# A change to a kernel

A Trainium2 kernel in raw Bass. Each change is traced through the code before it is run; then its result is given, and at the end why.

## The inputs

From the reference program:

~~~python
D_MODEL = 1024
BATCH = 1
SEQ = 128
DEPTH = 2
DEC_BATCH = 1
DEC_SEQ = 256
PAST_LEN = 128
GRID_W = 64
ROPE_BASE = 10000.0
EPS = 1e-6
Q_BLOCK = 128
N_ATTN = (DEPTH + 1) // 2
N_SSD = DEPTH // 2
A_HEADS = 4
A_DQK = 64
A_DV = 2 * A_DQK
A_QK_W = A_HEADS * 2 * A_DQK
A_V_W = A_HEADS * A_DV
B_HEADS = 4
B_NOPE = 128
B_ROPE = 64
B_DQK = B_NOPE + B_ROPE
B_DV = 128
B_Q_LORA = 384
B_KV_LORA = 256
ATTN_SPLITS = (A_QK_W, 2 * A_QK_W, 2 * A_QK_W + A_V_W, 2 * A_QK_W + A_V_W + B_Q_LORA,
               2 * A_QK_W + A_V_W + B_Q_LORA + B_KV_LORA)
ATTN_IN = 2 * A_QK_W + A_V_W + B_Q_LORA + B_KV_LORA + B_ROPE
ATTN_OUT = A_HEADS * A_DV + B_HEADS * B_DV
SSD_DI = 2 * D_MODEL
SSD_P = 64
SSD_H = SSD_DI // SSD_P
SSD_N = 128
SSD_G = 4
SSD_CONV = 3
SSD_CHUNK = 128
SSD_CONV_DIM = SSD_DI + 2 * SSD_G * SSD_N
SSD_IN = SSD_DI + SSD_CONV_DIM + 2 * SSD_H
SSD_SPLITS = (SSD_DI, SSD_DI + SSD_CONV_DIM)
XBC_SPLITS = (SSD_DI, SSD_DI + SSD_G * SSD_N)
N_EXPERTS = 16
TOP_K = 2
~~~

## The kernel

This version passes the check below. Parts that the changes do not touch are left out, as marked.

~~~python
from contextlib import ExitStack
import numpy as np
import concourse.bass as bass
from concourse import mybir
F32 = mybir.dt.float32
F32R = mybir.dt.float32r
ALU = mybir.AluOpType
ACT = mybir.ActivationFunctionType
AX = mybir.AxisListType
P = 128
D = 1024
KC = D // P
NPROMPT = 128
NLAT = 256
NTOK = NPROMPT + NLAT
TILES = NTOK // P
# ... lines 17 to 33 left out
SSD_G = 4
XCH = 16
PIECE = 2048
RAW = 3
SPL = 3
JOB_BANKS = 6
CORE_BANKS = 5
O_BANK = 5
MOD_BANK = 7
# ... lines 43 to 49 stand in the diff
TURN_BANK = 6
MOD_SETS = 6 * D // PIECE
MOD_PIECES = KC
MOD_GROUPS = PIECE // 512
MOD_W = 2 * PIECE // P
D_EXP = 256
PER_GRP = NEXP // NGRP
# ... lines 57 to 61 left out
UNIT = PIECE // 2
UP_PARTS, DOWN_PARTS = KC * 2 * D_EXP // UNIT, 2 * D // UNIT
def expert_order():
    def up(i):
        return [f"u{i}_{part}" for part in range(UP_PARTS)]
    def down(i):
        return [f"d{i}_{part}" for part in range(DOWN_PARTS)]
# ... lines 69 to 71 left out
SLOTS = 2 * RAW
# ... lines 73 to 113 left out
def plan_jobs():
# ... lines 115 to 118 left out
    for u in range(len(UNITS) + 2):
        if u < len(UNITS):
            names += [f"S{u}_0", f"S{u}_1"] if UNITS[u][0] == "A" else [f"S{u}_0"]
        if turned_at(u) is not None:
            names.append(f"turn{turned_at(u)}")
        if u >= 2:
            names.append(f"W{u - 2}")
        if 0 <= u - SUM_AT < HEADS:
            names.append(f"N_o{u - SUM_AT}")
# ... lines 128 to 134 left out
    def moe(layer):
        tok = numbered(f"tok{layer}_", 2 * TILES)
        shu = numbered(f"shu{layer}_", 4)
        add([f"norm{2 * layer + 1}", f"router{layer}"] + tok[:2] + [f"scores{layer}"] + tok[2:] +
            shu[:1] + [f"rank{layer}"] + shu[1:2] + [f"first{layer}"] + shu[2:3] + [f"place{layer}"] + shu[3:] +
            numbered(f"shd{layer}_", KC))
        add(numbered(f"comb{layer}_", KC))
# ... lines 142 to 145 left out
    def turned(hg):
        return ([f"bt{hg // 2}", f"cb{hg // 2}"] if hg % 2 == 0 else []) + [f"xt{hg}_0", f"xt{hg}_1"]
    def states(hg):
        return [f"st{hg}_0", f"st{hg}_1"]
    add(turned(0) + [f"z{XCH - 2}", f"z{XCH - 1}"] + states(0))
    for hg in range(2 * SSD_G):
        more = hg + 1 < 2 * SSD_G
        add([f"y{hg}_0"] + (turned(hg + 1) if more else []) + [f"y{hg}_1", f"y{hg}_2"] +
            (states(hg + 1) if more else []))
    add(numbered("N_y", SSD_G) + numbered("so", KC))
# ... lines 156 to 159 left out
    for n in range(at):
        b = turn % (CORE_BANKS if n in core else JOB_BANKS)
        where.append((b, uses[b]))
# ... lines 163 to 165 left out
JOB, BANK_OF = plan_jobs()
def plan_stream():
    last = {}
    stream = [("mod", (0, 0, m)) for m in range(RAW)]
# ... lines 170 to 173 left out
    for i, (kind, name, job) in enumerate(early):
        stream.append((kind, name))
        if 0 <= i - 2 < LATE_EARLY:
            stream.append(("mod", (0, 1, i - 2)))
        last[name] = JOB[job]
    stream += [("mod", (0, 1, i)) for i in range(LATE_EARLY, MOD_PIECES)]
    for i in range(4):
        stream.append(("split", f"wo{i}"))
# ... lines 182 to 189 left out
    for name, job in ssd:
        stream.append(("split", name))
# ... lines 192 to 194 left out
STREAM, LAST_JOB, LOOP_AT = plan_stream()
SPLITS = [name for kind, name in STREAM if kind == "split"]
SPLIT_NO = {name: i for i, name in enumerate(SPLITS)}
AT = {name: i for i, (kind, name) in enumerate(STREAM)}
CORE_MODS = [piece for pieces in PIECES_AT for piece in pieces]
CORE_SLOTS = (0, 3, 1, 4, 2, 5)
FIRST_MODS = [(0, 0, m) for m in range(RAW, MOD_PIECES)]
FIRST_SLOTS = (0, 3, 1, 4, 2)
# ... lines 203 to 209 stand in the diff
        if i < len(FIRST_SLOTS):
            slot = FIRST_SLOTS[i]
        else:
# ... lines 213 to 224 left out
def build(nc, inp, out):
    ctx = ExitStack()
    with ctx:
        base = 16512
        class Map:
            def __init__(self, at, end=229344):
                self.at, self.end = at, end
            def put(self, name, shape, dt=F32):
                t = nc.alloc_sbuf_tensor_at(name, [P] + shape, dt, offset=self.at)
# ... lines 234 to 237 left out
        raw = m.put("raw", [RAW, PIECE])
        whi = m.put("whi", [SPL, PIECE], F32R)
        wlo = m.put("wlo", [SPL, PIECE], F32R)
        modw = nc.alloc_sbuf_tensor_at("modw", [P, MOD_SLOTS, PIECE], F32, offset=base + RAW * PIECE * 4)
# ... lines 242 to 288 left out
        shared = nc.alloc_sbuf_tensor_at("shared", [P, 3, PIECE], F32, offset=low)
        raw_more = nc.alloc_sbuf_tensor_at("raw_more", [P, RAW, PIECE], F32, offset=low)
# ... lines 291 to 298 left out
        h_blk = nc.alloc_sbuf_tensor_at("h_blk", [P, MAX_BLOCKS * D], F32, offset=h_at)
        y_tok = nc.alloc_sbuf_tensor_at("y_tok", [P, TILES * D], F32, offset=h_at)
# ... lines 301 to 331 left out
        dts_at = mz.at
        dts = mz.put("dts", [8, TILES * 64])
# ... lines 334 to 340 left out
        s1a = mk.put("s1a", [512])
        s1b = nc.alloc_sbuf_tensor_at("s1b", [P, 512], F32, offset=dts_at + TILES * 64 * 4)
        s1 = (s1a, s1b)
# ... lines 344 to 350 stand in the diff
        xtok = mh.put("xtok", [2, TILES, 256])
        btok = mh.put("btok", [TILES, P])
        dskip.append(mh.put("dskip3", [P]))
# ... lines 354 to 357 left out
        def sq_slot(phase, kc):
            return kc if kc < SQS else kc - SQS + phase % 2
        def sq_base(phase):
            return sum(KC - 1 - p % 2 for p in range(phase))
        bank = [ctx.enter_context(nc.psum_tensor(f"bank{i}", [P, 512], F32)) for i in range(8)]
        cbm = [bank[CBM_BANK + dr][:, 0:NTOK].rearrange("p (t l) -> p t l", t=TILES) for dr in range(2)]
        acs_at = [bank[CBM_BANK][:, NTOK:NTOK + 64], bank[CBM_BANK][:, NTOK + 64:], bank[CBM_BANK + 1][:, NTOK:NTOK + 64]]
        dec_at = [bank[CBM_BANK + 1][:, NTOK + 64 + 32 * dr:NTOK + 96 + 32 * dr] for dr in range(2)]
        acs_dram = nc.dram_tensor("acs_rows", [64, NTOK], F32).ap()
        h_dram = [nc.dram_tensor(f"h_rows{layer}", [NTOK, D], F32).ap() for layer in range(DEPTH)]
        y_dram = [nc.dram_tensor(f"y_rows{layer}", [MAX_BLOCKS * P, D], F32).ap() for layer in range(DEPTH)]
        def sem(name):
            return ctx.enter_context(nc.semaphore(name))
        raw_in = [sem(f"raw_in{i}") for i in range(RAW)]
        mod_in = [sem(f"mod_in{i}") for i in range(MOD_SLOTS)]
        hi_done, lo_done, mod_used = sem("hi_done"), sem("lo_done"), sem("mod_used")
        jobs_done = sem("jobs_done")
        bank_taken = [sem(f"bank_taken{i}") for i in range(JOB_BANKS)]
        tables_in, x_in, katt_in, cache_in, kssd_in = (
            sem("tables_in"), sem("x_in"), sem("katt_in"), sem("cache_in"), sem("kssd_in"))
        silc_ready = sem("silc_ready")
        vec_in, first_low, first_pool = sem("vec_in"), sem("first_low"), sem("first_pool")
        modrow_ready, mod_turned, mod_ready = sem("modrow_ready"), sem("mod_turned"), sem("mod_ready")
        cos_done = sem("cos_done")
        xr_ready, shared_in = sem("xr_ready"), [sem(f"shared_in{i}") for i in range(3)]
        sq_ready, sq_used, h_ready, hhi_ready, hlo_ready = (
            sem("sq_ready"), sem("sq_used"), sem("h_ready"), sem("hhi_ready"), sem("hlo_ready"))
        dve_step = sem("dve_step")
        lam_in, first_by_dve, lam_exp = sem("lam_in"), sem("first_by_dve"), sem("lam_exp")
        asq_ready, rms_ready, roped = sem("asq_ready"), sem("rms_ready"), sem("roped")
        nmax_ready, w_ready = sem("nmax_ready"), sem("w_ready")
        o_done, o_taken, osq_ready, o_normed, ohi_ready, olo_ready = (
            sem("o_done"), sem("o_taken"), sem("osq_ready"), sem("o_normed"), sem("ohi_ready"), sem("olo_ready"))
        groups_ready, place_ready, kmoe_in, gain_ready = (
            sem("groups_ready"), sem("place_ready"), sem("kmoe_in"), sem("gain_ready"))
        class LoopSems:
            def __init__(self, layer):
                def own(name):
                    return sem(f"{name}_{layer}")
                self.e_in = [own(f"e_in{i}") for i in range(RAW_SLOTS)]
                self.e_lo = own("e_lo")
                self.e_used = own("e_used")
                self.e_hi = own("e_hi")
                self.next_in = own("next_in")
                self.perm_done, self.blk_hi_ready, self.blk_lo_ready = (
                    own("perm_done"), own("blk_hi_ready"), own("blk_lo_ready"))
                self.gate_ready, self.silu_ready, self.hid_ready = (
                    own("gate_ready"), own("silu_ready"), own("hid_ready"))
                self.turned, self.ht_hi_ready, self.ht_lo_ready = (
                    own("turned"), own("ht_hi_ready"), own("ht_lo_ready"))
                self.y_ready, self.y_out = own("y_ready"), own("y_out")
        loop_sems = [LoopSems(layer) for layer in range(DEPTH)]
        rows_out, tok_out, lists_ready, h0_in, h_in, pool_step = (
            sem("rows_out"), sem("tok_out"), sem("lists_ready"), sem("h0_in"), sem("h_in"), sem("pool_step"))
        y_in = sem("y_in")
# ... lines 413 to 417 left out
        dt_by_dve, dt_by_act, dt_ready, acs_out, rowb_in = (
            sem("dt_by_dve"), sem("dt_by_act"), sem("dt_ready"), sem("acs_out"),
            [sem(f"rowb_in{i}") for i in range(ROWS)])
        pads_ready, conv_ready, conv_out = sem("pads_ready"), sem("conv_ready"), sem("conv_out")
# ... lines 422 to 433 stand in the diff
        def k(name, i=0, n=None):
            a, b = KONST[name]
            return kon[:, a + i:(a + i + n if n else b)]
# ... lines 437 to 445 left out
        def finished(eng, job):
            eng.wait_ge(jobs_done, job + 1)
        def taken(eng, job):
            b, before = BANK_OF[job]
            eng.wait_ge(bank_taken[b], before + 1)
# ... lines 451 to 453 left out
        def raw_unit(j):
            slot = j % RAW_SLOTS
            return unit(raw if slot < SLOTS else raw_more, slot)
        def bk(job):
            return bank[BANK_OF[job][0]]
        def took(ins, job):
            ins.then_inc(bank_taken[BANK_OF[job][0]], 1)
        def piece(t, name):
            return t[:, SPLIT_NO[name] % SPL, :]
        block = ctx.enter_context(nc.Block())
        @block.sync
        def _(sp):
            def load(pos):
                if pos >= RAW:
                    kind, name = STREAM[pos - RAW]
                    if kind == "mod":
                        sp.wait_ge(mod_used, MOD_NO[name] + 1)
                    elif kind == "split":
                        sp.wait_ge(lo_done, SPLIT_NO[name] + 1)
                    else:
                        finished(sp, LAST_JOB[name])
                sp.dma_start(raw[:, pos % RAW, :], inp["stream"][pos]).then_inc(raw_in[pos % RAW], 16)
            def moe(layer):
# ... lines 477 to 480 left out
                for t in range(TILES):
                    for i in (2 * t, 2 * t + 1):
                        taken(sp, JOB[f"tok{layer}_{i}"])
                    sp.dma_start(h_dram[layer][t * P:(t + 1) * P, :], h_tok[:, t, :]).then_inc(tok_out, 16)
                sp.wait_ge(groups_ready, layer + 1)
                sp.wait_ge(lo_done, SPLIT_NO["sow7" if layer else "wo3"] + 1)
                sp.sem_inc(ls.e_lo, RAW_SLOTS)
                count = block_count(sp)
                with sp.Fori(0, count) as it:
                    grp = sp.value_load(blk_grp[0:1, bass.ds(it, 1)], min_val=0, max_val=NGRP - 1)
                    for j in range(GRP_UNITS):
                        if j == GRP_UNITS // 2:
# ... lines 493 to 496 left out
                            sp.dma_start(h_next[:, :].unsqueeze(1), h_blk3[:, bass.ds(following, 1), :]).then_inc(ls.next_in, 16)
                        if j == SLOTS + 2:
                            finished(sp, JOB[f"shu{layer}_1"])
# ... lines 500 to 507 left out
            for pos in range(RAW):
                load(pos)
# ... lines 510 to 512 left out
            for pos in range(RAW, AT["wo0"]):
                load(pos)
            for i, name in enumerate(CORE_MODS):
# ... lines 516 to 522 left out
                if i == len(CORE_MODS) - WO_KEPT:
                    for pos in range(AT["wo0"], AT["wo0"] + RAW):
                        load(pos)
                sp.dma_start(modw[:, slot, :], inp["wide_mods"][len(FIRST_MODS) + i]).then_inc(mod_in[slot], 16)
            for pos in range(AT["wo0"] + RAW, LOOP_AT[0]):
                load(pos)
            moe(0)
            for pos in range(LOOP_AT[0], AT["sow3"]):
                load(pos)
            def fetch_rows(n):
                hg, t = n // TILES, n % TILES
                for dr in range(2):
                    r = dr * 32 + 4 * hg
                    sp.dma_start(rowb[:, n % ROWS, dr, :].rearrange("p (h l) -> p h l", h=4),
                                 acs_dram[r:r + 4, t * P:(t + 1) * P].partition_broadcast(P)).then_inc(
                        rowb_in[n % ROWS], 16)
            def fetch_state(hg):
                if hg >= 2:
                    finished(sp, JOB[f"y{hg - 2}_2"])
# ... lines 542 to 549 left out
            for n in range(TILES * 2 * SSD_G):
                hg, t = divmod(n, TILES)
                if n >= 2:
                    finished(sp, JOB[f"y{(n - 2) // TILES}_{(n - 2) % TILES}"])
                if n + 2 < TILES * 2 * SSD_G:
                    fetch_rows(n + 2)
                if t == 1:
                    taken(sp, JOB[f"st{hg}_0"])
                    for dr in range(2):
                        sp.dma_start(out["new_s"][:, dr, hg * 256:(hg + 1) * 256],
                                     pf[:, dr * 256:(dr + 1) * 256]).then_inc(pf_out, 16)
                    if hg + 1 < 2 * SSD_G:
# ... lines 562 to 567 stand in the diff
            for kc in range(KC):
                taken(sp, JOB[f"comb1_{kc}"])
                sp.dma_start(out["yT"][:, kc, :], x[:, kc, :]).then_inc(stores, 16)
            sp.wait_ge(stores, 16 * (KC + 4))
        @block.gpsimd
        def _(pool):
            def low_step(q, i):
                w = slice(i * PIECE // LOW_STEPS, (i + 1) * PIECE // LOW_STEPS)
                pos = AT[SPLITS[q]]
                if i == 0:
                    pool.wait_ge(hi_done, q + 1)
                ins = pool.tensor_tensor(wlo[:, q % SPL, w], raw[:, pos % RAW, w], whi[:, q % SPL, w].bitcast(F32),
                                         ALU.subtract)
                if i == LOW_STEPS - 1:
                    ins.then_inc(lo_done, 1)
# ... lines 583 to 604 left out
            pos0 = AT["bqc01"]
            pool.wait_ge(raw_in[pos0 % RAW], 16 * (pos0 // RAW + 1))
            pool.wait_ge(mod_used, 5)
            pool.tensor_copy(whi[:, 0, UNIT:], raw[:, pos0 % RAW, UNIT:]).then_inc(first_pool, 1)
# ... lines 609 to 611 left out
            for i in range(2):
                part = slice(UNIT + 512 * i, UNIT + 512 * (i + 1))
                ins = pool.tensor_tensor(wlo[:, 0, part], raw[:, pos0 % RAW, part], whi[:, 0, part].bitcast(F32),
                                         ALU.subtract)
            ins.then_inc(lo_done, 1)
            pool.wait_ge(hlo_ready, KC)
            def low_to(name):
                while nlow[0] <= SPLIT_NO[name]:
# ... lines 620 to 627 left out
            cos2 = ka("cos").unsqueeze(1).to_broadcast([P, 2, NLAT])
# ... lines 629 to 642 left out
            pool.wait_ge(lo_done, SPLIT_NO["wo1"])
            nlow[0] = SPLIT_NO["wo1"]
            low_to("wo3")
            moe(0)
            low_to("sow0")
            taken(pool, JOB[f"comb0_{KC - 1}"])
            fill_results(1)
            wdt3 = dts[:, 4, :].rearrange("p (t d) -> p t d", t=TILES)
            def weighted_x(hg, half):
                if half == 0:
                    taken(pool, JOB[f"xt{hg}_1"])
                    if hg:
                        finished(pool, JOB[f"st{hg - 1}_1"])
                for i, (t, dr) in enumerate(((0, 0), (0, 1), (1, 0), (2, 1))):
                    h = dr * 32 + 4 * hg
                    if i // 2 == half:
                        pool.tensor_tensor(
# ... lines 660 to 670 stand in the diff
                    for dr in range(2):
                        i = (hg * 2 + t - 1) * 2 + dr
                        pool.wait_ge(row_exp, i + 1)
                        e4 = rowb[:, n % ROWS, dr, :].rearrange("p (h l) -> p h l", h=4)
                        pool.tensor_tensor(
                            e4, e4, bc[:, 4 + hg // 2, t * P:(t + 1) * P].unsqueeze(1).to_broadcast([P, 4, P]),
                            ALU.mult).then_inc(ce_ready, 1)
# ... lines 678 to 683 stand in the diff
                    low_step(SPLIT_NO["sow2"], hg - LOW_STEPS)
            nlow[0] = SPLIT_NO["sow3"]
            for c in range(XCH):
                pool.wait_ge(yhi_ready, c + 1)
                pool.tensor_tensor(ylo[:, c, :], xf[:, c, :], yhi[:, c, :].bitcast(F32),
                                   ALU.subtract).then_inc(ylo_ready, 1)
            pool.wait_ge(lo_done, SPLIT_NO["sow4"])
            nlow[0] = SPLIT_NO["sow4"]
# ... lines 692 to 694 left out
        def _(act):
            def split(q):
                pos = AT[SPLITS[q]]
                act.wait_ge(raw_in[pos % RAW], 16 * (pos // RAW + 1))
# ... lines 699 to 702 left out
                act.copy(whi[:, q % SPL, :], raw[:, pos % RAW, :]).then_inc(hi_done, 1)
            nsplit = [1]
            def split_to(name):
                while nsplit[0] <= SPLIT_NO[name]:
                    split(nsplit[0])
                    nsplit[0] += 1
            def mod_rows(s):
# ... lines 710 to 714 left out
                act.copy(modrow[:, :], bank[MOD_BANK][:, :]).then_inc(modrow_ready, 1)
# ... lines 716 to 719 left out
            def inverse_root(dst, n, w, feats):
                finished(act, n)
                act.activation(dst, bk(n)[:, 0:w], ACT.Ln, bias=k("eps"), scale=1.0 / feats).then_inc(log_done, 1)
                logs[0] += 1
                act.wait_ge(log_done, logs[0])
                took(act.activation(dst, dst, ACT.Exp, scale=-0.5), n)
# ... lines 726 to 734 left out
            def norm_affine(phase, kc):
# ... lines 736 to 738 left out
                for cls, (a, e) in enumerate(CLASSES):
                    ins = act.activation(hn[:, kc, a:e], hn[:, kc, a:e], ACT.Identity,
                                         bias=modcol(layer, 3 * which, kc, cls),
                                         scale=gain[:, phase, 2 * kc + cls:2 * kc + cls + 1])
# ... lines 743 to 764 left out
            for kc in range(KC):
                if kc >= SQS:
                    act.wait_ge(sq_used, kc - SQS + 1)
                if kc == SQS:
                    act.wait_ge(first_by_dve, 3)
                    act.activation(lam[:, 2:4], lam[:, 0:2], ACT.Exp).then_inc(lam_exp, 1)
# ... lines 771 to 775 left out
            act.wait_ge(raw_in[pos0 % RAW], 16 * (pos0 // RAW + 1))
            act.copy(whi[:, 0, 0:UNIT], raw[:, pos0 % RAW, 0:UNIT]).then_inc(hi_done, 1)
# ... lines 778 to 845 left out
            for u in range(len(UNITS) + 2):
                if u < len(UNITS):
# ... lines 848 to 852 left out
                    for i in range(2 if kind == "A" else 1):
                        job = JOB[f"S{u}_{i}"]
                        took(act.activation(e_sb[:, u % 2, i, 0:nk], bk(job)[:, 0:nk], ACT.Exp,
                                            bias=stat[:, u % 2, i:i + 1], scale=1.0,
# ... lines 857 to 859 left out
                if u >= 2:
# ... lines 861 to 866 left out
                    if (u - 2) % TILES == 1 and e >= 1:
# ... lines 868 to 870 left out
                        act.copy(o_sb[:, e - 1, :], bank[O_BANK + (e - 1) % 2][:, 0:NTOK]).then_inc(o_taken, 1)
# ... lines 872 to 882 left out
                if 0 <= u - WO_HI_AT < LOW_STEPS:
                    q, i = SPLIT_NO["wo0"], u - WO_HI_AT
                    if i == 0:
                        act.wait_ge(raw_in[AT["wo0"] % RAW], 16 * (AT["wo0"] // RAW + 1))
# ... lines 887 to 898 left out
            act.copy(hhi[:, h, :], bank[O_BANK + h % 2][:, 0:NTOK]).then_inc(ohi_ready, 1)
            nsplit[0] = SPLIT_NO["wo1"]
            def moe(layer, x_jobs):
# ... lines 902 to 923 left out
                def blk_part(it, base=PERM_BANK):
                    act.wait_ge(ls.perm_done, it * 2 + 2)
                    act.copy(blk_hi[:, 0:4, :], bank[base][:, :].rearrange("p (k f) -> p k f", k=4))
                    act.copy(blk_hi[:, 4:8, :], bank[base + 1][:, :].rearrange("p (k f) -> p k f", k=4)).then_inc(
# ... lines 928 to 932 left out
                def silu(it, i):
                    j = EXPERT_ORDER.index(f"u{i}_{UP_PARTS - 1}")
                    act.wait_ge(ls.e_used, it * GRP_UNITS + (j + 1 + SLOTS))
                    act.activation(sg_e[:, i % 2, :], bank[U_BANK + i % 2][:, 0:D_EXP], ACT.Silu).then_inc(
# ... lines 937 to 941 left out
                def result_out(it):
                    act.wait_ge(ls.e_used, it * GRP_UNITS + (GRP_UNITS + SLOTS))
                    act.wait_ge(ls.y_out, it * 16 + 16)
                    for half in range(2):
                        act.copy(y_sb[:, half * 512:(half + 1) * 512], bank[Y_BANK + half][:, :]).then_inc(ls.y_ready, 1)
                    act.wait_ge(ls.y_ready, it * 2 + 2)
# ... lines 948 to 1001 left out
            act.activation(dts[:, 7, 0:64], v("a_log"), ACT.Exp).then_inc(dt_by_act, 1)
# ... lines 1003 to 1009 left out
            def conv_silu(i, dst, c):
                act.wait_ge(conv_ready, i + 1)
                bias = v("conv_b", c, 1)
                act.activation(dst[:, 0:NPROMPT], ct[:, i % 2, 0:NPROMPT], ACT.Silu, bias=bias)
                act.activation(dst[:, NPROMPT:NTOK], ct[:, i % 2, NPROMPT + 1:NTOK + 1], ACT.Silu,
                               bias=bias).then_inc(conv_out, 1)
# ... lines 1016 to 1023 left out
            act.wait_ge(dt_by_dve, 1)
            act.activation(dts[:, 2, :], dts[:, 1, :], ACT.Exp, scale=-1.0).then_inc(dt_by_act, 1)
            act.wait_ge(dt_by_dve, 2)
            act.activation(dts[:, 5, :], dts[:, 3, :], ACT.Ln).then_inc(dt_by_act, 1)
# ... lines 1028 to 1034 left out
            act.activation(dts[:, 6, :], bk(n)[:, 192:384], ACT.Exp)
            took(act.copy(dts[:, 5, :], bk(n)[:, 0:192]), n)
            n = JOB["cs1"]
            finished(act, n)
            took(act.activation(dts[:, 3, :], bk(n)[:, 0:192], ACT.Exp), n)
            conv_step(4)
            conv_step(5)
            split_to("xsw0")
            n = JOB["csT"]
            finished(act, n)
# ... lines 1045 to 1052 stand in the diff
                split_to(f"xsw{i + 1}" if i < 7 else "zw0")
                conv_step(8 + 2 * i)
                conv_step(9 + 2 * i)
            conv_step(24)
# ... lines 1057 to 1060 left out
            for i in range(7):
                split_to(f"zw{i + 1}" if i < 6 else "sow0")
                gate_out(2 * i)
                gate_out(2 * i + 1)
            split_to("sow1")
            def turned_out(hg):
                if hg % 2 == 0:
                    n = JOB[f"bt{hg // 2}"]
# ... lines 1069 to 1075 stand in the diff
            def skip_weights(hg):
                if hg >= 2:
                    finished(act, JOB[f"y{hg - 2}_2"])
                for c in range(2):
                    act.activation(dskip[hg % 2 * 2 + c][:, :], k("ident"), ACT.Copy,
                                   scale=v("ssd_d", 2 * hg + c, 1)).then_inc(dskip_ready, 1)
            def third_high(i):
                q = SPLIT_NO["sow2"]
                if i == 0:
                    act.wait_ge(raw_in[AT["sow2"] % RAW], 16 * (AT["sow2"] // RAW + 1))
                w = slice(i * PIECE // LOW_STEPS, (i + 1) * PIECE // LOW_STEPS)
# ... lines 1087 to 1113 stand in the diff
                    if t == 0:
                        if hg:
                            act.wait_ge(pf_out, 32 * hg)
                        out_of(f"st{hg}_0", (pf[:, :], bk(JOB[f"st{hg}_0"])[:, 0:512]))
                    if t == 1 and hg + 1 < 2 * SSD_G:
# ... lines 1119 to 1122 left out
            nsplit[0] = SPLIT_NO["sow3"]
            act.wait_ge(y_ready, 2 * SSD_G * TILES)
# ... lines 1125 to 1130 left out
            for g in range(SSD_G):
# ... lines 1132 to 1134 left out
                if g + 1 < SSD_G:
# ... lines 1136 to 1141 left out
            act.wait_ge(pf_out, 32 * 2 * SSD_G)
            moe(1, JOB["so0"])
        @block.vector
        def _(dve):
            steps = [0]
            def step(ins):
                ins.then_inc(dve_step, 1)
                steps[0] += 1
            def settle():
                dve.wait_ge(dve_step, steps[0])
            def add_mod(layer, s):
                in_core = (layer, s) in CORE_SETS
                job = JOB[f"turn{CORE_SETS.index((layer, s))}"] if in_core else None
                from_bank = bk(job) if in_core else bank[TURN_BANK]
# ... lines 1156 to 1186 left out
            def norm(phase):
                if phase == 0:
                    dve.wait_ge(hi_done, 1)
                    dve.tensor_tensor(wlo[:, 0, 0:UNIT], raw[:, AT["bqc01"] % RAW, 0:UNIT],
                                      whi[:, 0, 0:UNIT].bitcast(F32), ALU.subtract).then_inc(first_low, 1)
                for kc in range(KC + AHEAD):
                    if kc < KC and phase:
                        scaled_x(kc)
                    if kc >= AHEAD:
                        d = kc - AHEAD
                        if d % 2:
                            dve.wait_ge(h_ready, KC * phase + d + 1)
                            step(dve.tensor_copy(hhi[:, d, :], hn[:, d, :]))
# ... lines 1200 to 1202 left out
                        dve.tensor_tensor(hlo[:, d, :], hn[:, d, :], hhi[:, d, :].bitcast(F32),
                                          ALU.subtract).then_inc(hlo_ready, 1)
# ... lines 1205 to 1324 left out
            def out_lo(h):
                dve.wait_ge(ohi_ready, h + 1)
                dve.tensor_tensor(hlo[:, h, :], o_sb[:, h, :], hhi[:, h, :].bitcast(F32), ALU.subtract).then_inc(
                    olo_ready, 1)
            dve.wait_ge(roped, 6)
            for u in range(len(UNITS) + 1):
# ... lines 1331 to 1341 left out
                if u >= 1:
# ... lines 1343 to 1353 left out
                    if kind == "A":
# ... lines 1355 to 1359 left out
                        dve.scalar_tensor_tensor(w_sb[:, w % 2, 0:nk], e_sb[:, w % 2, 0, 0:nk], st[:, 4:5],
                                                 e_sb[:, w % 2, 1, 0:nk], ALU.mult, ALU.subtract).then_inc(w_ready, 1)
# ... lines 1362 to 1380 left out
                if u >= WO_LO_AT:
                    q = SPLIT_NO["wo0"]
                    dve.wait_ge(hi_done, q + 1)
                    dve.wait_ge(lo_done, q)
                    for i in range(2 * (u - WO_LO_AT), 2 * (u - WO_LO_AT) + 2):
# ... lines 1386 to 1388 left out
                        if i == LOW_STEPS - 1:
                            ins.then_inc(lo_done, 1)
# ... lines 1391 to 1394 left out
            dve.tensor_tensor(hlo[:, h, :], bank[O_BANK + h % 2][:, 0:NTOK], hhi[:, h, :].bitcast(F32),
                              ALU.subtract).then_inc(olo_ready, 1)
# ... lines 1397 to 1508 left out
            def moe(layer):
# ... lines 1510 to 1532 left out
                def low_e(it, j):
                    dve.wait_ge(ls.e_hi, it * GRP_UNITS + (j + 1))
                    dve.tensor_tensor(unit(wlo, j), raw_unit(j), unit(whi, j).bitcast(F32),
                                      ALU.subtract).then_inc(ls.e_lo, 1)
# ... lines 1537 to 1541 left out
                def turned_lo(it, i):
                    dve.wait_ge(ls.ht_hi_ready, it * PER_GRP + (i + 1))
                    dve.tensor_tensor(ht_lo[:, i % 2, :, :], bank[T_BANK + i % 2][:, 0:2 * P].rearrange(
                        "p (c t) -> p c t", c=2), ht_hi[:, i % 2, :, :].bitcast(F32), ALU.subtract).then_inc(
                        ls.ht_lo_ready, 1)
                def one_block(it, last):
                    dve.tensor_copy(gate_now[:, :].unsqueeze(1), slot_row[:, bass.ds(it, 1), 0:PER_GRP]).then_inc(ls.gate_ready, 1)
# ... lines 1549 to 1588 left out
                for kc in range(KC):
                    residual(JOB[f"shd{layer}_{kc}"], layer, 5, kc)
                for kc in range(KC):
                    residual(JOB[f"comb{layer}_{kc}"], layer, 5, kc)
# ... lines 1593 to 1608 left out
            took(dve.tensor_tensor(dts[:, 0, :].rearrange("p (t d) -> p t d", t=TILES),
                                   bk(n)[:, 0:192].rearrange("p (t d) -> p t d", t=TILES),
                                   v("dt_bias").unsqueeze(1).to_broadcast([P, TILES, 64]), ALU.add), n)
            taken(dve, n)
            dve.scalar_tensor_tensor(dts[:, 1, :], dts[:, 0, :], -1.0, dts[:, 0, :], ALU.mult, ALU.max).then_inc(
                dt_by_dve, 1)
            dve.wait_ge(dt_by_act, 2)
            dve.tensor_scalar(dts[:, 3, :], dts[:, 2, :], 1.0, None, ALU.add).then_inc(dt_by_dve, 1)
            dve.wait_ge(dt_by_dve, 2)
            step(dve.tensor_scalar(dts[:, 4, :], dts[:, 3, :], -1.0, None, ALU.add))
            settle()
            step(dve.tensor_scalar(dts[:, 1, :], dts[:, 4, :], 0.0, None, ALU.is_equal))
            settle()
            step(dve.tensor_tensor(dts[:, 4, :], dts[:, 4, :], dts[:, 1, :], ALU.add))
            settle()
            step(dve.reciprocal(dts[:, 4, :], dts[:, 4, :]))
            dve.wait_ge(dt_by_act, 3)
            step(dve.tensor_tensor(dts[:, 5, :], dts[:, 5, :], dts[:, 1, :], ALU.add))
            settle()
            step(dve.tensor_tensor(dts[:, 5, :], dts[:, 5, :], dts[:, 4, :], ALU.mult))
            settle()
            step(dve.tensor_tensor(dts[:, 5, :], dts[:, 5, :], dts[:, 2, :], ALU.mult))
            settle()
            step(dve.scalar_tensor_tensor(dts[:, 0, :], dts[:, 0, :], 0.0, dts[:, 5, :], ALU.max, ALU.add))
            settle()
            step(dve.tensor_scalar(dts[:, 7, 0:64], dts[:, 7, 0:64], -1.0, None, ALU.mult))
            settle()
            dve.tensor_tensor(dts[:, 1, :].rearrange("p (t d) -> p t d", t=TILES),
                              dts[:, 0, :].rearrange("p (t d) -> p t d", t=TILES),
                              dts[:, 7, 0:64].unsqueeze(1).to_broadcast([P, TILES, 64]), ALU.mult).then_inc(dt_ready, 1)
            def conv(i):
                job, c = (JOB[f"bc{i}"], XCH + i) if i < 8 else (JOB[f"xs{i - 8}"], i - 8)
                taken(dve, job)
                if i >= 2:
                    dve.wait_ge(conv_out, i - 1)
                w = NTOK + 1
                t = ct[:, i % 2, 0:w]
                step(dve.tensor_scalar(t, cv[:, i % 2, 0:w], v("conv_w", c, 1), None, ALU.mult))
                settle()
                step(dve.scalar_tensor_tensor(t, cv[:, i % 2, 1:1 + w], v("conv_w", 24 + c, 1), t, ALU.mult, ALU.add))
                settle()
                dve.scalar_tensor_tensor(t, cv[:, i % 2, 2:2 + w], v("conv_w", 48 + c, 1), t, ALU.mult,
                                         ALU.add).then_inc(conv_ready, 1)
            for i in range(4):
# ... lines 1653 to 1664 stand in the diff
                ts = slice(t * P, (t + 1) * P)
                finished(dve, n)
                both = slice(2 * hg, 2 * hg + 2)
                ins = dve.tensor_tensor(xf[:, both, ts], bk(n)[:, 0:2 * P].rearrange("p (c l) -> p c l", c=2),
                                        z[:, both, ts], ALU.mult)
                took(ins, n)
                taken(dve, n)
                dve.sem_inc(y_ready, 1)
            dec3 = dts[:, 6, :].rearrange("p (t d) -> p t d", t=TILES)
            for t in range(TILES):
                step(dve.tensor_copy(acs_at[t], dts[:, 5, t * 64:(t + 1) * 64]))
            for dr in range(2):
                step(dve.tensor_copy(dec_at[dr], dec3[:, 1 + dr, 32 * dr:32 * dr + 32]))
            settle()
            dve.wait_ge(kssd_in, 32)
            def masked_cb(g):
                n = JOB[f"cb{g}"]
                finished(dve, n)
                if g:
                    dve.wait_ge(seg_masked, 12 * g)
                c3 = bk(n)[:, 0:NTOK].rearrange("p (t l) -> p t l", t=TILES)
                dve.tensor_tensor(cbm[0], c3, ks("upto").unsqueeze(1).to_broadcast([P, TILES, P]), ALU.mult)
                took(dve.tensor_tensor(cbm[1], c3, ks("since").unsqueeze(1).to_broadcast([P, TILES, P]),
                                       ALU.mult), n)
                taken(dve, n)
            def next_state(hg):
                dve.wait_ge(s0_in[hg % 2], 16 * (hg // 2 + 1))
                for dr in range(2):
                    dve.tensor_tensor(
                        s1[hg % 2][:, dr * 256:(dr + 1) * 256].rearrange("p (h d) -> p h d", h=4),
                        s0[:, hg % 2, dr * 256:(dr + 1) * 256].rearrange("p (h d) -> p h d", h=4),
                        dec_at[dr][:, 4 * hg:4 * hg + 4].unsqueeze(2).to_broadcast([P, 4, 64]), ALU.mult).then_inc(s0_decayed, 1)
                n = JOB[f"st{hg}_1"]
# ... lines 1698 to 1704 stand in the diff
                    finished(dve, JOB[f"y{(n - SEGS) // TILES}_{(n - SEGS) % TILES}"])
                for dr in range(2):
                    h = dr * 32 + 4 * hg
# ... lines 1708 to 1714 stand in the diff
            dve.wait_ge(lo_done, q)
# ... lines 1716 to 1736 stand in the diff
            def add_group_squares(g):
                for i in range(1, 4):
                    dve.wait_ge(ysq_ready, 4 * g + i + 1)
# ... lines 1740 to 1743 left out
            for g in range(SSD_G):
# ... lines 1745 to 1749 left out
                if g + 1 < SSD_G:
                    add_group_squares(g + 1)
            q = SPLIT_NO["sow3"]
            dve.wait_ge(hi_done, q + 1)
            dve.wait_ge(lo_done, q)
            dve.tensor_tensor(wlo[:, q % SPL, :], raw[:, AT["sow3"] % RAW, :], whi[:, q % SPL, :].bitcast(F32),
                              ALU.subtract).then_inc(lo_done, 1)
# ... lines 1757 to 1760 left out
        def _(pe):
# ... lines 1762 to 1770 left out
            def split_in(name):
                pe.wait_ge(lo_done, SPLIT_NO[name] + 1)
            def mod_piece(name):
                layer, s, m_ = name
                if name in AT:
                    pos = AT[name]
                    pe.wait_ge(raw_in[pos % RAW], 16 * (pos // RAW + 1))
                    w = raw[:, pos % RAW, :]
# ... lines 1779 to 1787 left out
                for grp in range(MOD_GROUPS):
                    ins = pe.matmul(bank[MOD_BANK][32 * grp:32 * grp + 32, :], silc[:, m_, :],
# ... lines 1790 to 1792 left out
            def turn_mod(layer, s):
                in_core = (layer, s) in CORE_SETS
                dst = opened(JOB[f"turn{CORE_SETS.index((layer, s))}"]) if in_core else bank[TURN_BANK]
# ... lines 1796 to 1866 left out
            for i, name in enumerate(("wq012", "wq345")):
                pos = AT[name]
                pe.wait_ge(raw_in[pos % RAW], 16 * (pos // RAW + 1))
# ... lines 1870 to 1880 left out
            pe.wait_ge(raw_in[pos % RAW], 16 * (pos // RAW + 1))
# ... lines 1882 to 2161 left out
            dta = dts[:, 1, :].rearrange("p (t d) -> p t d", t=TILES)
# ... lines 2163 to 2178 left out
            for t in range(TILES):
                ins = pe.transpose(dst[0:64, t * P:(t + 1) * P], dts[:, 5, t * 64:(t + 1) * 64], k("ident"))
# ... lines 2181 to 2186 left out
            def turned(hg):
# ... lines 2188 to 2198 left out
                for j, tiles in enumerate(((0, 1), (2,))):
                    dst = opened(JOB[f"xt{hg}_{j}"])
# ... lines 2201 to 2205 left out
            def states(hg):
                taken(pe, JOB[f"bt{hg // 2}"])
                pe.wait_ge(xw_ready, 4 * hg + 4)
                for j in range(2):
                    dst = opened(JOB[f"st{hg}_{j}"])
# ... lines 2211 to 2215 left out
            def outputs(hg, t):
                n = TILES * hg + t
                dst = opened(JOB[f"y{hg}_{t}"])
                taken(pe, JOB[f"xt{hg}_1"])
                pe.wait_ge(dskip_ready, 2 * hg + 2)
                def skip(c):
                    for p_ in range(2):
                        cols = slice(64 * p_, 64 * p_ + 64)
# ... lines 2224 to 2229 stand in the diff
                    pe.wait_ge(s0_in[hg % 2], 16 * (hg // 2 + 1))
                    taken(pe, JOB[f"st{hg}_1"])
                for c in range(2):
                    if c:
                        skip(1)
                    terms = []
# ... lines 2236 to 2242 stand in the diff
                            first_chunk = (t == 1) if dr == 0 else (t == 2)
                            st = s0[:, hg % 2, :] if first_chunk else s1[hg % 2][:, :]
                            for p_ in range(2):
                                i = 2 * c + p_
                                o = dr * 256 + i * 64
                                terms.append((p_, st[:, o:o + 64], rowb[:, n % ROWS, dr, i * P:(i + 1) * P]))
                    for j, (p_, lhs, rhs) in enumerate(terms):
                        ins = pe.matmul(dst[64 * p_:64 * p_ + 64, c * P:(c + 1) * P], lhs, rhs,
                                        start=False, stop=j >= len(terms) - 2, skip_group_check=True)
# ... lines 2252 to 2256 left out
            for hg in range(2 * SSD_G):
                outputs(hg, 0)
                if hg + 1 < 2 * SSD_G:
# ... lines 2260 to 2262 left out
                if hg + 1 < 2 * SSD_G:
# ... lines 2264 to 2278 left out
            def out_chunks(jobs, g):
                steps = [(kc, i) for kc in range(4 * g, 4 * g + 4) for i in jobs]
                if g == SSD_G - 1:
# ... lines 2282 to 2294 left out
            for g in range(SSD_G):
                out_chunks(range(SPL), g)
                if g + 2 < SSD_G:
                    group_sum(g + 2)
            for i in range(SPL, KC):
                split_in(f"sow{i}")
                opened(JOB[f"so{i}"])
                for g in range(SSD_G):
# ... lines 2303 to 2357 left out
def lay_experts(a):
    out = np.empty((DEPTH, NGRP, GRP_UNITS, P, UNIT), np.float32)
    for layer in range(DEPTH):
        for g in range(NGRP):
            for j, name in enumerate(EXPERT_ORDER):
                e, part = g * PER_GRP + int(name[1]), int(name[3])
# ... lines 2364 to 2452 left out
~~~

## The check

Each version is built for the chip and then run in the instruction-level simulator with its race detector on. The run must end, and the outputs must be finite and agree with the reference within bounds. A version can fail by a data race, a semaphore race, a deadlock, NaN or inf, wrong values, a read of memory that it has not written, or a refusal by the build. The simulator fills memory that was never written with NaN and refuses most reads of bytes that still belong to an earlier tile.

## Change 1, to the kernel above

~~~diff
--- before.py
+++ after.py
@@ -43,7 +43,6 @@
 MOD_SLOTS = 2 * SPL
 ROWS, SEGS = 4, 3
 LOW_STEPS = 4
-TINY = 1e-36
 CBM_BANK = 6
 AHEAD = 3
 LN_EXP = 6
@@ -203,7 +202,7 @@
 WIDE_MODS = FIRST_MODS + CORE_MODS
 MODS = [(0, 0, m) for m in range(RAW)] + FIRST_MODS + [(0, 1, m) for m in range(MOD_PIECES)] + CORE_MODS
 MOD_NO = {name: i for i, name in enumerate(MODS)}
-SOW_AT = {9: "sow3", 16: "sow4", 23: "sow5"}
+SOW_AT = {23: "sow5"}
 def wide_places():
     where, before, last, uses, turn = {}, {}, [None] * MOD_SLOTS, [0] * MOD_SLOTS, 0
     for i, name in enumerate(WIDE_MODS):
@@ -344,7 +343,9 @@
         pf = mk.put("pf", [512])
         rowb = mk.put("rowb", [ROWS, 2, 512])
         dskip = [mk.put("dskip0", [P]), mk.put("dskip1", [P]),
-                 nc.alloc_sbuf_tensor_at("dskip2", [P, P], F32, offset=dts_at)]
+                 nc.alloc_sbuf_tensor_at("dskip2", [P, P], F32, offset=dts_at + 5 * TILES * 64 * 4)]
+        xdt = [raw[:, AT[name] % RAW, 0:2 * TILES * 256].rearrange("p (d t c) -> p d t c", d=2, t=TILES)
+               for name in ("sow0", "sow1")]
         mh = Map(low, free)
         seg = mh.put("seg", [SEGS, 2, 512])
         xw = mh.put("xw", [4, 256])
@@ -422,12 +423,13 @@
         wdt_ready, xw_ready, s0_in, s0_decayed, pf_out = (
             sem("wdt_ready"), sem("xw_ready"), [sem("s0_in0"), sem("s0_in1")], sem("s0_decayed"),
             sem("pf_out"))
-        seg_clamped, seg_exp, seg_masked, row_exp, ce_ready, dskip_ready, y_ready = (
-            sem("seg_clamped"), sem("seg_exp"), sem("seg_masked"), sem("row_exp"), sem("ce_ready"),
+        seg_formed, seg_exp, seg_masked, row_exp, ce_ready, dskip_ready, y_ready = (
+            sem("seg_formed"), sem("seg_exp"), sem("seg_masked"), sem("row_exp"), sem("ce_ready"),
             sem("dskip_ready"), sem("y_ready"))
         ysq_ready, ysq_added, yn_ready, yhi_ready, ylo_ready = (
             sem("ysq_ready"), sem("ysq_added"), sem("yn_ready"), sem("yhi_ready"), sem("ylo_ready"))
         stores, log_done = sem("stores"), sem("log_done")
+        xdt_ready = sem("xdt_ready")
         def v(name, i=0, n=None):
             a, b = VEC[name]
             return vec[:, a + i:(a + i + n if n else b)]
@@ -562,6 +564,9 @@
                         fetch_state(hg + 1)
                 if n in SOW_AT:
                     load(AT[SOW_AT[n]])
+            finished(sp, JOB[f"y{2 * SSD_G - 1}_{TILES - 1}"])
+            load(AT["sow3"])
+            load(AT["sow4"])
             for pos in range(AT["sow6"], LOOP_AT[1]):
                 load(pos)
             moe(1)
@@ -660,11 +665,24 @@
                             xw[:, i, :].rearrange("p (h d) -> p h d", h=4),
                             xtok[:, hg % 2, t, :].rearrange("p (h d) -> p h d", h=4),
                             wdt3[:, t, h:h + 4].unsqueeze(2).to_broadcast([P, 4, 64]), ALU.mult).then_inc(xw_ready, 1)
+            dt4 = dts[:, 0, :].rearrange("p (t r h) -> p t r h", t=TILES, r=2)
+            def stepped_x(hg, t):
+                pool.wait_ge(lo_done, SPLIT_NO["sow1" if hg % 2 else "sow0"] + 1)
+                taken(pool, JOB[f"xt{hg}_1"])
+                if hg >= 2:
+                    finished(pool, JOB[f"y{hg - 2}_{TILES - 1}"])
+                pool.tensor_tensor(
+                    xdt[hg % 2][:, :, t, :].rearrange("p r (h d) -> p r h d", h=4),
+                    xtok[:, hg % 2, t, :].rearrange("p (h d) -> p h d", h=4).unsqueeze(1).to_broadcast([P, 2, 4, 64]),
+                    dt4[:, t, :, 4 * hg:4 * hg + 4].unsqueeze(3).to_broadcast([P, 2, 4, 64]),
+                    ALU.mult).then_inc(xdt_ready, 1)
             pool.wait_ge(wdt_ready, 1)
             pool.wait_ge(conv_out, 24)
             finished(pool, JOB["z15"])
             weighted_x(0, 0)
             weighted_x(0, 1)
+            for t in range(TILES):
+                stepped_x(0, t)
             for hg in range(2 * SSD_G):
                 for t in range(1, TILES):
                     n = TILES * hg + t
@@ -678,6 +696,8 @@
                 if hg + 1 < 2 * SSD_G:
                     weighted_x(hg + 1, 0)
                     weighted_x(hg + 1, 1)
+                    for t in range(TILES):
+                        stepped_x(hg + 1, t)
                 if hg == LOW_STEPS:
                     pool.wait_ge(lo_done, SPLIT_NO["sow2"])
                 if hg >= LOW_STEPS:
@@ -1045,8 +1065,6 @@
             took(act.copy(acsT[0:64, :], bk(n)[0:64, 0:NTOK]), n)
             taken(act, n)
             act.dma_start(acs_dram, acsT[0:64, :]).then_inc(acs_out, 16)
-            act.wait_ge(dt_by_dve, 3)
-            act.activation(dts[:, 7, :], dts[:, 7, :], ACT.Ln).then_inc(dt_by_act, 1)
             conv_step(6)
             conv_step(7)
             for i in range(8):
@@ -1069,7 +1087,7 @@
                     out_of(f"bt{hg // 2}", (btok[:, :, :], bk(n)[:, 0:NTOK].rearrange("p (t n) -> p t n", t=TILES)))
                 if hg >= 2:
                     act.wait_ge(xw_ready, 4 * (hg - 1))
-                    finished(act, JOB[f"y{hg - 2}_2"])
+                    act.wait_ge(xdt_ready, TILES * (hg - 1))
                 out_of(f"xt{hg}_0", (xtok[:, hg % 2, 0:2, :],
                                      bk(JOB[f"xt{hg}_0"])[:, 0:512].rearrange("p (t c) -> p t c", t=2)))
                 out_of(f"xt{hg}_1", (xtok[:, hg % 2, 2, :], bk(JOB[f"xt{hg}_1"])[:, 0:256]))
@@ -1087,27 +1105,21 @@
                 ins = act.copy(whi[:, q % SPL, w], raw[:, AT["sow2"] % RAW, w])
                 if i == LOW_STEPS - 1:
                     ins.then_inc(hi_done, 1)
-            bias3 = dts[:, 7, :].rearrange("p (t d) -> p t d", t=TILES)
             skip_weights(0)
             gate_out(XCH - 2)
             finished(act, JOB["z15"])
             turned_out(0)
             gate_out(XCH - 1)
             exp_and_log()
-            act.wait_ge(dt_by_dve, 4)
             for hg in range(2 * SSD_G):
                 for t in range(TILES):
                     n = TILES * hg + t
                     for dr in range(2):
-                        act.wait_ge(seg_clamped, 2 * n + dr + 1)
-                        for i in range(4):
-                            h = dr * 32 + 4 * hg + i
-                            part = seg[:, n % SEGS, dr, i * P:(i + 1) * P]
-                            ins = act.activation(part, part, ACT.Exp,
-                                                 bias=bias3[:, t, h:h + 1], scale=1.0)
-                        ins.then_inc(seg_exp, 1)
+                        act.wait_ge(seg_formed, 2 * n + dr + 1)
+                        act.activation(seg[:, n % SEGS, dr, :], seg[:, n % SEGS, dr, :],
+                                       ACT.Exp).then_inc(seg_exp, 1)
                     if t < TILES - 1:
-                        act.wait_ge(seg_clamped, 2 * (n + 1) + 2)
+                        act.wait_ge(seg_formed, 2 * (n + 1) + 2)
                         for dr in range(2):
                             act.activation(rowb[:, (n + 1) % ROWS, dr, :], rowb[:, (n + 1) % ROWS, dr, :],
                                            ACT.Exp).then_inc(row_exp, 1)
@@ -1653,12 +1665,7 @@
                 conv(i)
             taken(dve, JOB["cs1"])
             dve.tensor_tensor(dts[:, 4, :], dts[:, 3, :], dts[:, 0, :], ALU.mult).then_inc(wdt_ready, 1)
-            dve.tensor_scalar(dts[:, 7, :], dts[:, 0, :], TINY, None, ALU.max).then_inc(dt_by_dve, 1)
-            for i in range(4, 12):
-                conv(i)
-            dve.wait_ge(dt_by_act, 4)
-            dve.tensor_tensor(dts[:, 7, :], dts[:, 7, :], dts[:, 5, :], ALU.subtract).then_inc(dt_by_dve, 1)
-            for i in range(12, 24):
+            for i in range(4, 24):
                 conv(i)
             def gated(hg, t):
                 n = JOB[f"y{hg}_{t}"]
@@ -1698,7 +1705,7 @@
                 finished(dve, n)
                 dve.wait_ge(s0_decayed, 2 * (hg + 1))
                 took(dve.tensor_tensor(s1[hg % 2][:, :], s1[hg % 2][:, :], bk(n)[:, 0:512], ALU.add), n)
-            def clamped(n):
+            def differences(n):
                 hg, t = divmod(n, TILES)
                 dve.wait_ge(rowb_in[n % ROWS], 32 * (n // ROWS + 1))
                 if n >= SEGS:
@@ -1708,7 +1715,7 @@
                     dve.tensor_tensor(seg[:, n % SEGS, dr, :].rearrange("p (h l) -> p h l", h=4),
                                       rowb[:, n % ROWS, dr, :].rearrange("p (h l) -> p h l", h=4),
                                       acs_at[t][:, h:h + 4].unsqueeze(2).to_broadcast([P, 4, P]),
-                                      ALU.min).then_inc(seg_clamped, 1)
+                                      ALU.subtract).then_inc(seg_formed, 1)
             masked_cb(0)
             q = SPLIT_NO["sow1"]
             dve.wait_ge(hi_done, q + 1)
@@ -1716,21 +1723,21 @@
             dve.tensor_tensor(wlo[:, q % SPL, :], raw[:, AT["sow1"] % RAW, :], whi[:, q % SPL, :].bitcast(F32),
                               ALU.subtract).then_inc(lo_done, 1)
             finished(dve, JOB["z15"])
-            clamped(0)
-            clamped(1)
+            differences(0)
+            differences(1)
             for n in range(TILES * 2 * SSD_G):
                 hg, t = divmod(n, TILES)
                 for dr in range(2):
                     dve.wait_ge(seg_exp, 2 * n + dr + 1)
                     s4 = seg[:, n % SEGS, dr, :].rearrange("p (h l) -> p h l", h=4)
-                    dve.tensor_tensor(s4, s4, cbm[dr][:, t, :].unsqueeze(1).to_broadcast([P, 4, P]),
-                                      ALU.mult).then_inc(seg_masked, 1)
+                    dve.scalar_tensor_tensor(s4, s4, 1.0, cbm[dr][:, t, :].unsqueeze(1).to_broadcast([P, 4, P]),
+                                             ALU.min, ALU.mult).then_inc(seg_masked, 1)
                 if n % 6 == 5 and hg + 1 < 2 * SSD_G:
                     masked_cb(n // 6 + 1)
                 if n:
                     gated((n - 1) // TILES, (n - 1) % TILES)
                 if n + 2 < TILES * 2 * SSD_G:
-                    clamped(n + 2)
+                    differences(n + 2)
                 if t == 0:
                     next_state(hg)
             gated(2 * SSD_G - 1, TILES - 1)
@@ -2224,6 +2231,7 @@
                         pe.matmul(dst[cols, c * P:(c + 1) * P], dskip[hg % 2 * 2 + c][:, cols],
                                   xf[:, 2 * hg + c, t * P:(t + 1) * P], start=True, stop=False, skip_group_check=True)
                 skip(0)
+                pe.wait_ge(xdt_ready, n + 1)
                 pe.wait_ge(seg_masked, 2 * n + 2)
                 if t:
                     pe.wait_ge(ce_ready, 4 * hg + 2 * t)
@@ -2236,7 +2244,7 @@
                     for dr in range(2):
                         for p_ in range(2):
                             i = 2 * c + p_
-                            terms.append((p_, xtok[:, hg % 2, t, i * 64:(i + 1) * 64],
+                            terms.append((p_, xdt[hg % 2][:, dr, t, i * 64:(i + 1) * 64],
                                           seg[:, n % SEGS, dr, i * P:(i + 1) * P]))
                     if t:
                         for dr in range(2):
~~~

### Trace

1. The hunks in order.
 - `TINY` goes.
 - `SOW_AT` keeps only `{23: "sow5"}`.
 - `dskip2` moves from `dts_at` to `dts_at + 5 * TILES * 64 * 4`; `xdt` views the raw slots of sow0 and sow1.
 - `seg_clamped` becomes `seg_formed`; `xdt_ready` is new.
 - SP loads sow3 and sow4 after y7_2.
 - GpSimd gains `stepped_x`, called for hg 0 and for each hg+1.
 - ScalarE loses the Ln on `dts[:, 7, :]` and the waits for `dt_by_dve` 3 and 4; `turned_out` swaps a wait on y{hg-2}_2 for `xdt_ready`; the four biased Exps become one.
 - VectorE loses the two `dts[:, 7]` steps, subtracts instead of taking the minimum, and masks with `scalar_tensor_tensor` (min 1.0, mult).
 - TensorE waits for `xdt_ready` and reads `xdt` instead of `xtok`.

2. `xdt` shape. A slot has 2048 floats per partition and the view takes 2·3·256 = 1536, split d, t, c. `"p (d t c)"` gives steps 768, 256, 1. The slice `xdt[hg % 2][:, :, t, :]` is [P, 2, 256], reshaped to [P, 2, 4, 64]. `xtok` broadcasts over r, and `dt4[:, t, :, 4*hg:4*hg+4]` is [P, 2, 4] with steps 32 and 1, broadcast over 64. Each operand has three free dims, which the 3-D patterns of a tensor_tensor hold, and all sit in SBUF, legal for GpSimd. Index dr·32 + 4hg + i matches `h = dr * 32 + 4 * hg` in `weighted_x`.

3. Does `dts[:, 0]` still hold dt when GpSimd reads it? Its last visible write is the max/add step on VectorE, followed by settles; `wdt_ready` is incremented by a later instruction that reads it, and GpSimd waits for `wdt_ready` first. The old `dskip2` would have overwritten floats 0..127 of it; the new place is floats 960..1087. `s1b` covers 192..703, so dt (0..191) and wdt (768..959) stay whole.

4. Is `dts[:, 5]` dead when `dskip2` is written there? Its readers are the TensorE transposes of csT, which ScalarE waited for with `finished(act, n)`, and the VectorE copies into `acs_at`. The first write is `skip_weights(1)`; its call lies in unprinted lines, but an in-loop call follows `act.wait_ge(seg_formed, 1)`. VectorE signals that after the copies and their `settle()`. `dec3` uses row 6, untouched. Only `skip_weights(0)` is printed before the loop, and it writes `dskip0` and `dskip1`.

5. The removed waits. VectorE once got `dt_by_act` 4 before using `dts[:, 5]`. Is row 5 still ordered before the `acs_at` copies? ScalarE waits csT, whose transposes read row 5, before conv_step(6). `conv(23)` on VectorE waits `conv_out` 22, which comes from ScalarE's conv_silu work after that wait. The chain holds. `dt_by_act` now stops at 3 and `dt_by_dve` at 2; the printed waits ask at most 3 and 2. Row 7 keeps only its first 64 columns in use.

6. Does writing `xdt[0]` hit a live raw slot? `stepped_x(0, 0)` waits `lo_done >= SPLIT_NO["sow0"] + 1`, which `low_to("sow0")` on GpSimd itself reaches; the subtraction was preceded by `hi_done`, so both readers are past. For `xdt[1]` the wait is sow1+1, which VectorE posts before its loop, after `hi_done` of sow1. sow2's increment follows at hg 7, after `pool.wait_ge(lo_done, SPLIT_NO["sow2"])` at hg 4. The increments are chained one after another, so no wait can be met by a different one.

7. When does the next load reach those slots? sow3 and sow4 are three positions on, the same slots. Both now follow `finished(sp, JOB["y7_2"])`. By the PE's program order, matmuls complete in order, as the Trainium skill's tensor engine page states, so every read of `xdt` is over. sow5 at n = 23 goes to sow2's slot, not used by `xdt`, and waits `lo_done` for sow2. Each `raw_in` belongs to one slot, so the changed load order leaves its counts intact.

8. Could late loads deadlock? ScalarE sets `nsplit[0]` to sow3 only after the loop and waits `y_ready` 24; VectorE takes sow3 after its group loop; TensorE needs only the first `SPL` = 3 pieces before `split_in("sow3")`. None of these precedes y7_2.

9. `xdt` reuse. For hg 2, `stepped_x` waits y0_2; for hg 7, y5_2. TensorE at n = 0 waits `xdt_ready` 1, at n = 13 (hg 4, t 1) 14, at n = 23 24; GpSimd increments in exactly that order. 8·3 = 24 in total.

10. `xtok` reuse. `turned_out(2)` waits `xdt_ready` 3 and `xw_ready` 4, so both GpSimd readers of hg 0 are done; `turned_out(7)` waits 18, hg 0..5 done. Outputs on TensorE no longer read `xtok`. `btok` is overwritten after the bt job, which stands behind the earlier states in TensorE's order. `skip_weights` carries its own wait on y{hg-2}_2.

11. A cycle among GpSimd, ScalarE and TensorE? In trip hg GpSimd finishes the ce products, then waits `xt{hg+1}_1`, `st{hg}_1` and y{hg-1}_2. y{hg-1}_2 needs ce products and `xdt` from earlier trips only. ScalarE's wait inside trip hg asks for `stepped_x(hg-1)`, made in trip hg-2. Every edge points back.

12. Values. `rowb - acs_at` is acs_l − acs_s, whose Exp is the decay; the old form added log dt, now carried by `xdt`. Inside the mask the difference is at most 0 up to rounding, so min 1.0 is harmless. Dropping the `TINY` floor changes nothing visible.

13. Can Exp overflow outside the mask? There the difference is positive, up to the summed dt·|a| over 128 steps, and above about 88 gives inf. Then `ALU.min` with 1.0 gives 1, and the masked `cbm` is 0, giving 0, not NaN. The sizes of dt and a_log are not printed, and the stated condition is on outputs; an inf would stay inside `seg` until the min. This remains a risk, not a finding.

14. The masking instruction: `s4` [P, 4, 128] and `cbm` broadcast, two free dims each, a scalar immediate, one PSUM input, within VectorE's limit of one. It waits `seg_exp` 2n+dr+1; the single Exp still increments once per dr, 48 in all. ScalarE's rowb Exp waits `seg_formed` 2(n+1)+2, after both subtractions read rowb.

15. Weighing: no printed line leaves a race, cycle or bad operand. The riskiest new access is GpSimd's write into the raw slots, closed by the `lo_done` waits and by `finished(sp, JOB[f"y{2 * SSD_G - 1}_{TILES - 1}"])`. The remaining doubt is an intermediate inf, taken away by `ALU.min`. The forecast is that the version passes.

Verdict before the run: it passes the check (chance of passing: 77 in 100).

### Result

The version produced NaN or inf.

~~~text
NonfiniteError: dt.float32@seg_135_set+512:[[3072, 128], [1, 512]]_acted has 1878 nonfinite elements, 2.8656005859375%
~~~

## Trying a fix

Step 13 named this fault but trusted the later min. Offset 512 in a 3072-float row is `seg` slot 0, dr 1, as ScalarE's `Exp` writes it: 1878 inf, refused before VectorE's `ALU.min`. The clamp must precede the exponential; on VectorE it keeps the single `Exp` without bias.

~~~diff
--- before.py
+++ after.py
@@ -1713,8 +1713,12 @@
                 for dr in range(2):
                     h = dr * 32 + 4 * hg
-                    dve.tensor_tensor(seg[:, n % SEGS, dr, :].rearrange("p (h l) -> p h l", h=4),
-                                      rowb[:, n % ROWS, dr, :].rearrange("p (h l) -> p h l", h=4),
-                                      acs_at[t][:, h:h + 4].unsqueeze(2).to_broadcast([P, 4, P]),
-                                      ALU.subtract).then_inc(seg_formed, 1)
+                    step(dve.tensor_tensor(seg[:, n % SEGS, dr, :].rearrange("p (h l) -> p h l", h=4),
+                                           rowb[:, n % ROWS, dr, :].rearrange("p (h l) -> p h l", h=4),
+                                           acs_at[t][:, h:h + 4].unsqueeze(2).to_broadcast([P, 4, P]),
+                                           ALU.subtract))
+                settle()
+                for dr in range(2):
+                    dve.tensor_scalar(seg[:, n % SEGS, dr, :], seg[:, n % SEGS, dr, :], 0.0, None,
+                                      ALU.min).then_inc(seg_formed, 1)
             masked_cb(0)
             q = SPLIT_NO["sow1"]
~~~

Every input of the `seg` Exp is now at most 0, so its result is at most 1; entries outside the mask still become 0. `settle()` orders the clamp behind both subtractions, and `seg_formed` still rises twice per n, after `rowb` was read. No wait on another engine is added. The remaining risk is a second fault, in the `xdt` slots, the late loads or the moved `dskip2`, that the first stop hid; the trace found none. A pass is likely. Chance of passing: 86 in 100.

The patched version passed the check.

The pass confirms that the nonfinite `Exp` result was the only fault the check found. The patch cures it by bounding the exponent; it was not run on a chip. The patch costs an extra VectorE instruction per direction and a `settle()` per n. The `ALU.min` with 1.0 in the masking instruction is now redundant and could go.

## Why change 1 failed

The rule is that an activation's result, even an intermediate one, may not be NaN or inf: the check's list of failures names "NaN or inf" without limiting it to outputs, and the message refuses the activation's own result.

Before the change, `ALU.min` of row and own sum stood in front of Exp, whose bias then subtracted the own sum, so, up to rounding, no exponent passed the log of dt floored at `TINY`.

On a chip, by the code, an inf would become 1 under `ALU.min` and meet a masked zero, so only the checker objects. That was not tried on a chip.

The trace in hindsight. Step 13 failed, and step 15 repeated it. Step 13 worked out the overflow and the later `ALU.min`, then closed it with "the stated condition is on outputs; an inf would stay inside `seg` until the min". That reading was not checked against the check's list of failures, where "NaN or inf" stands on its own.

The sizes of dt and `a_log` are not printed, so certainty was not available. Yet in the removed lines the minimum stood before the Exp. Dropping it there leaves the exponent without a bound for masked pairs, enough to rank "NaN or inf" first among the ways to fail. Step 12 weighed the difference only inside the mask, and step 15 called the doubt "taken away by `ALU.min`", which acts only after the Exp has written its own result.

The trace named no second fault, and the pass of the patched version showed none.

To carry over. When a change moves a clamp from before an exponential to after it, bound the exponent over masked elements too, and test each intermediate result, not only the outputs, against a checker that refuses inf on the way.
